# A change to a kernel

A Trainium2 kernel in Tile. Each change is traced through the code before it is run; then its result is given, and at the end why.

## The inputs

From the reference program:

~~~python
D_MODEL = 1024
BATCH = 1
SEQ = 512
DEPTH = 2
N_A_LAYERS = DEPTH // 2
N_B_LAYERS = DEPTH - N_A_LAYERS
A_HEADS = 8
A_HEAD_DIM = 128
A_WIDTH = A_HEADS * A_HEAD_DIM
A_CONV = 4
A_CHUNK = 64
B_HEADS = 16
B_GROUPS = 2
B_HPG = B_HEADS // B_GROUPS
B_HEAD_DIM = 64
B_WIDTH = B_HEADS * B_HEAD_DIM
N_BRANCH = 3
L_CMP = 32
CMP_STRIDE = 16
CMP_HIDDEN = 256
L_SLC = 64
N_SEL = 16
WINDOW = 512
Q_BLOCK = 64
NUM_BUCKETS = 32
MAX_DISTANCE = 128
EPS = 1e-6
NEG_INF = -1e30
SEL_BOOST = 1e9
kernel_name = "yoco_deltanet_nsa_hybrid"
_drawn_inputs = setup_inputs
def setup_inputs(seed: int = 0) -> dict:
    key = jax.random.key(seed)
    ks = jax.random.split(key, 24)
    f32 = jnp.float32
    def nrm(k, shape, scale):
        return jax.random.normal(k, shape, f32) * scale
    a_cols = 4 * A_WIDTH + 2 * A_HEADS
    b_cols = 4 * B_WIDTH + N_BRANCH * B_HEADS
    dt = jnp.exp(jax.random.uniform(ks[9], (N_A_LAYERS, A_HEADS), f32, math.log(1e-3), math.log(1e-1)))
    return {
        "x": nrm(ks[0], (BATCH, SEQ, D_MODEL), 1.0),
        "c": nrm(ks[1], (BATCH, D_MODEL), 1.0),
        "rel_bias": nrm(ks[2], (NUM_BUCKETS, B_HEADS), 0.3),
        "ada_w": nrm(ks[3], (DEPTH, D_MODEL, 3 * D_MODEL), 0.5 * D_MODEL ** -0.5),
        "ada_b": nrm(ks[4], (DEPTH, 3 * D_MODEL), 0.02),
        "norm_g": 1.0 + nrm(ks[5], (DEPTH, D_MODEL), 0.02),
        "a_in_w": nrm(ks[6], (N_A_LAYERS, D_MODEL, a_cols), D_MODEL ** -0.5),
        "a_conv_w": nrm(ks[7], (N_A_LAYERS, A_CONV, 3 * A_WIDTH), A_CONV ** -0.5),
        "a_A_log": jnp.log(jax.random.uniform(ks[8], (N_A_LAYERS, A_HEADS), f32, 1.0, 16.0)),
        "a_dt_bias": dt + jnp.log(-jnp.expm1(-dt)),
        "a_onorm_g": 1.0 + nrm(ks[10], (N_A_LAYERS, A_HEAD_DIM), 0.02),
        "a_out_w": nrm(ks[11], (N_A_LAYERS, A_WIDTH, D_MODEL), A_WIDTH ** -0.5),
        "kv_norm_g": 1.0 + nrm(ks[12], (D_MODEL,), 0.02),
        "kv_w": nrm(ks[13], (D_MODEL, 6 * B_GROUPS * B_HEAD_DIM), D_MODEL ** -0.5),
        "cmp_pos_k": nrm(ks[14], (L_CMP, B_HEAD_DIM), 0.1),
        "cmp_pos_v": nrm(ks[15], (L_CMP, B_HEAD_DIM), 0.1),
        "cmp_k_w1": nrm(ks[16], (L_CMP * B_HEAD_DIM, CMP_HIDDEN), (L_CMP * B_HEAD_DIM) ** -0.5),
        "cmp_k_w2": nrm(ks[17], (CMP_HIDDEN, B_HEAD_DIM), CMP_HIDDEN ** -0.5),
        "cmp_v_w1": nrm(ks[18], (L_CMP * B_HEAD_DIM, CMP_HIDDEN), (L_CMP * B_HEAD_DIM) ** -0.5),
        "cmp_v_w2": nrm(ks[19], (CMP_HIDDEN, B_HEAD_DIM), CMP_HIDDEN ** -0.5),
        "b_in_w": nrm(ks[20], (N_B_LAYERS, D_MODEL, b_cols), D_MODEL ** -0.5),
        "b_out_w": nrm(ks[21], (N_B_LAYERS, B_WIDTH, D_MODEL), B_WIDTH ** -0.5),
        "final_g": 1.0 + nrm(ks[22], (D_MODEL,), 0.02),
    }
def setup_inputs(seed=0):
    import zlib
    import numpy as np
    out = dict(_drawn_inputs(seed))
    spreads = {}
    factors = {'rel_bias': 6.507,
     'ada_b': 3.477,
     'norm_g': 7.825,
     'a_onorm_g': 8.0,
     'kv_norm_g': 8.0,
     'cmp_pos_k': 8.0,
     'cmp_pos_v': 8.0,
     'cmp_k_w1': 5.271,
     'cmp_k_w2': 5.335,
     'final_g': 2.826}
    for name, (base, spread) in spreads.items():
        noise = np.random.default_rng([zlib.crc32(name.encode()), seed]).standard_normal(out[name].shape)
        drawn = base * np.exp(spread * noise) if base else spread * noise
        out[name] = __import__('jax').numpy.asarray(drawn.astype(out[name].dtype))
    for name, factor in factors.items():
        out[name] = (out[name] * factor).astype(out[name].dtype)
    return out
~~~

## The kernel

This version passes the check below. Parts that the changes do not touch are left out, as marked.

~~~python
from contextlib import ExitStack
from functools import partial
import numpy as np
import concourse.bass as bass
import concourse.tile as tile
from concourse import mybir
from concourse._compat import with_exitstack
F32 = mybir.dt.float32
F32R = mybir.dt.float32r
BF = mybir.dt.bfloat16
AF = mybir.ActivationFunctionType
ALU = mybir.AluOpType
AX = mybir.AxisListType
P = 128
T = 512
KT = 8
EPS = 1e-6
CST = {}
def _consts():
    parts = []
    def add(name, a):
        a = np.asarray(a, np.float32).reshape(P, -1)
        off = sum(x.shape[1] for x in parts)
        parts.append(a)
# ... lines 25 to 35 left out
def V(ap, off, dims):
    return bass.AP(tensor=ap.tensor, offset=ap.offset + off, ap=[list(ap.ap[0])] + [list(d) for d in dims])
def bc(ap, n):
    return ap.unsqueeze(len(ap.shape)).to_broadcast(list(ap.shape) + [n])
@with_exitstack
def tile_hybrid_trunk(ctx: ExitStack, tc: tile.TileContext, A, out, dbg=None):
    nc = tc.nc
    dbg = dbg or {}
    def pool(name, bufs, space=None):
        kw = {} if space is None else {"space": space}
        return ctx.enter_context(tc.tile_pool(name=name, bufs=bufs, **kw))
    cp = pool("const", 1)
    big = pool("big", 1)
    wp = pool("wp", 2)
    tp = pool("tmp", 11)
    pd = pool("psd", 2, bass.MemoryType.PSUM)
    pm = pool("psm", 3, bass.MemoryType.PSUM)
    dr = pool("scr", 1, bass.MemoryType.DRAM)
    def dump(name, ap):
        if name in dbg:
            nc.sync.dma_start(dbg[name], ap)
# ... lines 57 to 60 left out
    def tt(eng, o, a, b, op):
        eng.tensor_tensor(out=o, in0=a, in1=b, op=op)
    def act(o, i, fn=AF.Copy, **kw):
        nc.scalar.activation(o, i, fn, **kw)
    def tmp(name, shape=(P, T), dt=F32):
        return tp.tile(list(shape), dt, name=name, tag="t")
# ... lines 67 to 70 left out
    def arena(tag, name, dt=F32):
        return big.tile([P, 4096], dt, name=name, tag=tag)
    def by8(t):
        return t.rearrange("p (k t) -> p k t", k=8)
    def by84(t):
        return t.rearrange("p (h n f) -> p h n f", h=8, n=4)
    ident = cp.tile([P, P], F32, name="ident")
    ones = cp.tile([P, P], F32, name="ones")
    colp = cp.tile([P, A["cols"].shape[1]], F32, name="colp")
    rows = cp.tile([P, 16], F32, name="rows")
    pos = cp.tile([P, 2, 16], F32, name="pos")
    w2 = cp.tile([P, 2, 2, 64], F32, name="w2")
    rbt = cp.tile([33, 16], F32, name="rbt")
    nc.sync.dma_start(colp, A["cols"])
    nc.vector.memset(ones, 1.0)
    class Shared:
        def __init__(self, name):
            self.t, self.o = cp.tile([P, 1920], F32, name=name, tag="phase"), 0
# ... lines 89 to 107 left out
    epst = cp.tile([P, 1], F32, name="epst")
    nc.vector.memset(epst, EPS)
    arenas = {t: arena(t, "ar" + t) for t in "AKNYX"}
    V_ = big.tile([P, 4096], F32, name="arV", tag="V")
    arenas["V"] = V_
    def load_w(src):
        raw = wp.tile([P, KT, P], F32, name="wraw", bufs=3)
        nc.sync.dma_start(raw, src)
        return raw
    def split_w(raw, on_pool=4, parts=None, split=False, src=None):
        hi, lo = parts or (wp.tile([P, KT, P], F32R, name=n, bufs=3) for n in ("whi", "wlo"))
        if src is not None:
            act(hi, raw)
            act(lo, hi.bitcast(F32), scale=-1.0)
            nc.gpsimd.dma_start(lo, src, accum_op=ALU.add)
            return hi, lo
        q = 2 if split else KT
        act(hi[:, :q], raw[:, :q])
        if split:
            nc.vector.tensor_copy(hi[:, q:], raw[:, q:])
        h = KT - on_pool
        if split:
            tt(nc.vector, lo[:, :2], raw[:, :2], hi[:, :2].bitcast(F32), ALU.subtract)
            tt(nc.vector, lo[:, 2:h], raw[:, 2:h], hi[:, 2:h].bitcast(F32), ALU.subtract)
        elif h:
            tt(nc.vector, lo[:, :h], raw[:, :h], hi[:, :h].bitcast(F32), ALU.subtract)
        if h < KT:
            tt(nc.gpsimd, lo[:, h:], raw[:, h:], hi[:, h:].bitcast(F32), ALU.subtract)
        return hi, lo
    def dense_steps(src, xh, xl, name, on_pool=4, raw=None, parts=None, tag="d", done=None, ahead=True, adds=False):
        raw = raw if raw is not None else load_w(src)
        if ahead:
            yield None
        wh, wl = split_w(raw, on_pool, parts, src=src if adds else None)
        if ahead:
            yield None
        ps = (pd if tag == "d" else pm).tile([P, T], F32, name=name, tag=tag)
        for k in range(KT):
            nc.tensor.matmul(ps, wh[:, k], xh[:, k], start=(k == 0), stop=False)
            yield ps
            nc.tensor.matmul(ps, wl[:, k], xh[:, k], start=False, stop=False)
            yield ps
            nc.tensor.matmul(ps, wh[:, k], xl[:, k], start=False, stop=(k == KT - 1))
            if k == KT - 1 and done:
                done(ps)
            yield ps
    def gate_steps(src, xh, xl, name, done):
        raw = load_w(src)
        yield None
        w = wp.tile([P, KT, P], F32R, name="whi", bufs=3)
        act(w[:, :, 0:64], raw[:, :, 0:64])
        tt(nc.vector, w[:, :, 64:128], raw[:, :, 0:64], w[:, :, 0:64].bitcast(F32), ALU.subtract)
        yield None
        ps = pd.tile([P, T], F32, name=name, tag="d")
        for k in range(KT):
            for x in (xh, xl):
                nc.tensor.matmul(ps, w[:, k], x[:, k], start=(k == 0 and x is xh), stop=(k == KT - 1 and x is xl))
                if k == KT - 1 and x is xl:
                    done(ps)
                yield ps
    def dense(*a, **kw):
        for ps in dense_steps(*a, ahead=False, **kw):
            pass
        return ps
    todo, later, clock = [], [], [0]
    def after(n, f):
        later.append((clock[0] + n, f))
# ... lines 175 to 183 left out
    chain = []
    class Ahead:
        def __init__(self, steps, early=False):
            self.steps, self.n, self.stage, self.i, self.early = steps, 0, 0, len(chain), early
            chain.append(self)
        def go(self, stage):
            while self.stage < stage:
                next(self.steps)
                self.stage += 1
        def __iter__(self):
            return self
        def __next__(self):
            self.go(2)
            self.n += 1
            near, far = (chain[self.i + i] if self.i + i < len(chain) else None for i in (1, 2))
            if self.n == 2 and near:
                near.go(2)
            if self.n == 4 and far:
                far.go(2 if far.early else 1)
            if self.n == 6 and self.i + 3 < len(chain):
                if chain[self.i + 3].early:
                    chain[self.i + 3].go(1)
            return next(self.steps)
    def fill(n):
        while n > 0 and todo:
            if next(todo[0], None) is None:
                todo.pop(0)
# ... lines 211 to 213 left out
    def residual(wsrc, h_, l_, gate, xin, xout, name, after, tags="dddddddd"):
        sums = []
        def done(j, ps):
# ... lines 217 to 221 left out
            else:
                sums.append(sq)
            after(j)
        return [dense_steps(wsrc[j], h_, l_, f"{name}{j}", tag=tags[j], done=partial(done, j)) for j in range(3, KT)], sums, done
    nsmall = [0]
    def rsqrt(dst, src, scale):
        nsmall[0] += 1
        shape = list(src.shape)
        x = tp.tile(shape, F32, name=f"nx{nsmall[0]}", tag="nx", bufs=2)
        w = tp.tile(shape, F32, name=f"nw{nsmall[0]}", tag="nw", bufs=2)
        ts(nc.vector, x, src, scale, EPS)
# ... lines 233 to 235 left out
        for _ in range(3):
            stt(w, dst, -0.5, dst, ALU.mult, ALU.mult)
            tt(nc.vector, w, w, x, ALU.mult)
            stt(dst, w, 1.5, dst, ALU.add, ALU.mult)
    mod = cp.tile([P, 2, 24], F32, name="mod")
    csil = cp.tile([P, 8], F32, name="csil")
    act(csil, c_col, AF.Exp, scale=-1.0)
    nc.vector.tensor_scalar_add(csil, csil, 1.0)
    nc.vector.reciprocal(csil, csil)
    tt(nc.vector, csil, csil, c_col, ALU.mult)
    scb = cp.tile([P, KT, 32], F32, name="scb", tag="scb")
    nc.vector.tensor_copy(scb, bc(csil, 32))
    part, due, loaded = [None], [], []
    pieces = iter(range(32))
    def ada_end():
        while loaded:
            loaded.pop(0)()
        while due:
            due.pop(0)()
    def ada_piece(space=None):
        i = next(pieces)
        while due:
            due.pop(0)()
        q, k = i // 4, i % 4 * 2
        l, q = ((0, 4), (0, 5), (1, 2), (1, 3), (1, 0), (1, 1), (1, 4), (1, 5))[q]
        if space is None:
            w = wp.tile([P, 2, T], F32, name=f"aw{i}", tag="wraw", bufs=3)
        else:
            w = space[:, i % 2 * 1024:][:, :1024].rearrange("p (a f) -> p a f", a=2)
        nc.sync.dma_start(w, A["ada_w"][l, q][:, k:k + 2])
        def add():
            if k == 0:
                part[0] = tp.tile([P, T], F32, name=f"ap{i}", tag="ap", bufs=1) if space is None else space[:, 2048:][:, :T]
            for e in range(2):
                c = csil[:, k + e:k + e + 1]
                if k + e == 0:
                    act(part[0], w[:, e], scale=c)
                else:
                    stt(part[0], w[:, e], c, part[0], ALU.mult, ALU.add)
            if k == 6:
                due.append(partial(finish, part[0]))
        def finish(part):
            ps = bank(f"as{i}")
            for j in range(4):
                nc.tensor.transpose(ps[:, j], part[:, j * P:(j + 1) * P], ident)
            m = mod[:, l, 4 * q:4 * q + 4]
            nc.vector.tensor_reduce(out=m, in_=ps, axis=AX.X, op=ALU.add)
            tt(nc.vector, m, m, adab[:, l, 4 * q:4 * q + 4], ALU.add)
        while loaded:
            loaded.pop(0)()
        loaded.append(add)
    xT = by8(arenas["A"])
    xsrc = A["xT"].rearrange("(k p) t -> p k t", p=P)
    spaces = [arena(t, f"as{t}") for t in ("xh", "xl")]
    wk = [arenas[t].rearrange("p (k c) -> p k c", k=KT) for t in "XV"]
    chunks = [spaces[k // 4][:, k % 4 * 1024:][:, :1024].rearrange("p (k f) -> p k f", k=KT) for k in range(KT)]
    for k in range(KT):
        nc.sync.dma_start(chunks[k], A["ada_s"][k])
        if k == 0:
# ... lines 295 to 300 stand in the diff
        act(r, r, AF.Exp, scale=-0.5)
        return r
    gs = cp.tile([P, 2, KT], F32, name="gs")
    kT = by8(arenas["K"])
    xh, xl = by8(arena("N", "xsh", F32R)), by8(arena("Y", "xsl", F32R))
    open_ps = [(pd if i < 2 else pm).tile([P, T], F32, name=f"pc{i}", tag="d" if i < 2 else "s") for i in range(4)]
    acc = tmp("rs0acc")
    order = lambda *e: tc.manual_schedule(engines={getattr(mybir.EngineType, n) for n in e})
    ordered = ExitStack()
    ordered.enter_context(order("PE"))
    adab1 = cp.tile([P, 8], F32, name="adab1")
    nc.vector.tensor_scalar_add(adab1, adab[:, 0, 8:16], 1.0)
    def square(k):
        sq = acc if k == 0 else tmp(f"rs0sq{k}")
        act(sq, xT[:, k], AF.Square)
        if k:
            tt(nc.vector, acc, acc, sq, ALU.add)
    sums0 = {}
    def gain_sums(k):
        with tc.high_priority(offset=200):
            ps = pm.tile([P, P], F32, name=f"gain{k}", tag="m")
            for i in range(KT):
                g = i % 4
                nc.tensor.matmul(ps[32 * g:32 * g + 32], scb[:, i], chunks[k][:, i], start=(i < 4), stop=(i >= 4), tile_position=(0, 32 * g))
            sums0[k] = tmp(f"gainp{k}", (P, P))
            act(sums0[k], ps)
    def gain(k):
        with tc.high_priority(offset=200):
            ps = pm.tile([P, P], F32, name=f"gainc{k}", tag="m")
            nc.tensor.transpose(ps, sums0[k], ident)
            g = gs[:, 0, k:k + 1]
            nc.vector.tensor_reduce(out=g, in_=V(ps, 0, [[32, 4]]), axis=AX.X, op=ALU.add)
            nc.vector.tensor_scalar(out=g, in0=g, scalar1=adab1[:, k:k + 1], scalar2=normg[:, 0, k:k + 1], op0=ALU.add, op1=ALU.mult)
            act(xh[:, k], xT[:, k], scale=g)
            stt(xl[:, k], xT[:, k], g, xh[:, k].bitcast(F32), ALU.mult, ALU.subtract)
    parts0 = {}
    def key_weights(k):
        if k % 2 == 0:
            parts0[k] = [wp.tile([P, 2, T], F32R, name=n, bufs=3) for n in ("whi", "wlo")]
        hi, lo = (t[:, k % 2] for t in parts0[k - k % 2])
# ... lines 341 to 346 stand in the diff
        hi, lo = key_weights(k)
        if k + 1 < KT:
            gain_sums(k + 1)
        for i, (w, x) in enumerate(((hi, xh), (lo, xh), (hi, xl))):
            for c, ps in enumerate(open_ps):
                nc.tensor.matmul(ps, w[:, c * P:(c + 1) * P], x[:, k], start=(i == 0 and k == 0), stop=(i == 2 and k == KT - 1))
            if i == 0 and k + 1 < KT:
                gain(k + 1)
        for j in ((), (), (0,), (1, 2), (3, 4), (5, 6, 7), (), ())[k]:
            square(j)
        if k == 5:
# ... lines 358 to 369 stand in the diff
        nc.sync.dma_start(t, A[n])
    cw = convw[:, 0:8]
    edge, bsum = cp.tile([P, 8, 3], F32, name="edge"), cp.tile([P, 8], F32, name="bsum")
    tt(nc.vector, edge[:, :, 1], cw[:, :, 0], cw[:, :, 1], ALU.add)
    tt(nc.vector, edge[:, :, 0], edge[:, :, 1], cw[:, :, 2], ALU.add)
    nc.vector.tensor_copy(edge[:, :, 2], cw[:, :, 0])
    tt(nc.vector, bsum, edge[:, :, 0], cw[:, :, 3], ALU.add)
    def taps(ct, dst, src):
        act(dst, src, scale=convw[:, ct, 3:4])
        for k in range(3):
# ... lines 380 to 395 stand in the diff
            ps = pm.tile([P, T], F32, name=f"shift{i}", tag="m")
            for k in range(KT):
                g = k % 4
                nc.tensor.matmul(ps[32 * g:32 * g + 32], scb[:, k], shw[i][:, k], start=(k < 4), stop=(k >= 4), tile_position=(0, 32 * g))
            sums0[i] = tmp(f"shiftp{i}")
            act(sums0[i], ps)
    def shift(i):
        with tc.high_priority(offset=200):
            ps = bank(f"shiftc{i}")
            for j in range(4):
                nc.tensor.transpose(ps[:, j], sums0[i][:, j * P:(j + 1) * P], ident)
            m = mod[:, 0, 4 * i:4 * i + 4]
            nc.vector.tensor_reduce(out=m, in_=V(ps, 0, [[P, 4], [32, 4]]), axis=AX.X, op=ALU.add)
            tt(nc.vector, m, m, adab[:, 0, 4 * i:4 * i + 4], ALU.add)
# ... lines 410 to 438 stand in the diff
        for i in range(4):
            h = 4 * half + i
            ready(16 + h)
            sq.append(tmp(f"sq{src.name}{h}"))
            act(sq[i], src[:, h], AF.Square)
        return sq
    def sumsq_part(sq, ps, half):
        for i in range(4):
            nc.tensor.matmul(ps[32 * i:32 * i + 32], C("sel32").rearrange("p (j c) -> p j c", j=2)[:, half], sq[i],
                             start=(half == 0), stop=(half == 1), tile_position=(0, 32 * i))
    def sumsq_cols(ps, dst, name, between=0, also=()):
        sr = tmp("ssr" + name)
        act(sr, ps)
        for f in also:
            f()
        fill(between)
        ps = bank("sst" + name)
        for n in range(4):
            nc.tensor.transpose(ps[:, n], sr[:, n * P:(n + 1) * P], ident)
        for j in range(2):
            nc.vector.tensor_copy(dst[:, 4 * j:4 * j + 4], V(ps, j, [[32, 4], [P, 4]]))
    def tbl(name):
        return ta(8, 4)
    vN = by84(arenas["V"])
    vT = {}
    silu, silu_at = {}, {}
    def ready(ct):
        while todo and (ct not in silu or clock[0] < silu_at[ct] + 26):
            fill(3)
        settle(silu[ct])
    def conv_steps(ct, dst, on_pool, adds=False, first=False):
        def taps_of(ps):
            act(dst, ps, scale=convw[:, ct, 3:4])
            for k in range(3):
                s = 3 - k
                stt(dst[:, s:], ps[:, :T - s], convw[:, ct, k:k + 1], dst[:, s:], ALU.mult, ALU.add)
        def done(ps):
            if first:
                with tc.high_priority(offset=800):
                    taps_of(ps)
            else:
                taps_of(ps)
            silu[ct] = lambda: act(dst, dst, AF.Silu)
            silu_at[ct] = clock[0]
            after(22, silu[ct])
        return dense_steps(A["wA"][ct], xh, xl, f"pc{ct}", on_pool, done=done, adds=adds)
    def run(steps):
        for _ in steps:
            pass
    def with_pieces(steps):
        for i, s in enumerate(steps):
            if i == 13:
                ada_piece()
            yield s
        ada_piece()
    def value(h):
        vT[h] = tmp(f"vT{h}")
        steps = conv_steps(8 + h, vT[h], 8, adds=True, first=h < 3)
        yield from steps if h < 4 else with_pieces(steps)
    def value_rows(h):
        ready(8 + h)
        ps = bank(f"vt{h}")
        for n in range(4):
            nc.tensor.transpose(ps[:, n], vT[h][:, n * P:(n + 1) * P], ident)
        for n in range(4):
            act(vN[:, h, n], ps[:, n], scale=rkb[:, h, n:n + 1])
    zT = by8(arenas["X"])
    zslot = lambda h: (h + 4) % 8
    qT = xT
    def gate_proj(h):
        def done(ps):
            act(zT[:, zslot(h)], ps, AF.Silu)
# ... lines 511 to 523 stand in the diff
        yield None
        w0[j] = split_w(raw, src=A["wO"][j])
        yield None
# ... lines 527 to 532 stand in the diff
    psab = pm.tile([P, T], F32, name="psab", tag="m")
    for k in range(KT):
        g = k % 4
        nc.tensor.matmul(psab[32 * g:32 * g + 32], wab[:, k], xT[:, k], start=(k < 4), stop=(k >= 4), tile_position=(0, 32 * g))
    abp = tmp("abp")
    act(abp, psab)
    taps(7, kT[:, 7], kn[7])
    fill(4)
    ps = bank("psab2")
    for n in range(4):
        nc.tensor.transpose(ps[:, n], abp[:, n * P:(n + 1) * P], ident)
    abt = ta(16, 4)
    beta, gg, tx, te, tu = tbl("beta"), tbl("gg"), tbl("tx"), tbl("te"), tbl("tu")
    egc, gcc, erest, egl = tbl("egc"), tbl("gcc"), tbl("erest"), tbl("egl")
    fl = lambda a: a.rearrange("p h n -> p (h n)")
    ksq = by8(arenas["V"])
    def bias_of_keys(i):
        ps = pm.tile([P, T], F32, name=f"bk{i}", tag="m")
        for k in range(KT):
            g = k % 4
            nc.tensor.matmul(ps[32 * g:32 * g + 32], shb[:, k], wk[i][:, k], start=(k < 4), stop=(k >= 4), tile_position=(0, 32 * g))
        part = tmp(f"bkp{i}")
        nc.vector.tensor_copy(part, ps)
        return part
    def keys(i, part):
        h = slice(4 * i, 4 * i + 4)
        ps = bank(f"bkc{i}")
        for j in range(4):
            nc.tensor.transpose(ps[:, j], part[:, j * P:(j + 1) * P], ident)
        nc.vector.tensor_reduce(out=bk[:, h], in_=V(ps, 0, [[P, 4], [32, 4]]), axis=AX.X, op=ALU.add)
        tt(nc.vector, edge[:, h], edge[:, h], bc(bk[:, h], 3), ALU.mult)
        tt(nc.vector, kT[:, h, 0:3], kT[:, h, 0:3], edge[:, h], ALU.subtract)
        tt(nc.vector, bsum[:, h], bsum[:, h], bk[:, h], ALU.mult)
        for h in range(4 * i, 4 * i + 4):
            act(kT[:, h], kT[:, h], AF.Silu, bias=bsum[:, h:h + 1])
            if h == 4 * i + 3:
                for j in range(4 * i, h + 1):
                    act(ksq[:, j], kT[:, j], AF.Square)
    with tc.high_priority(offset=400):
        nc.vector.tensor_reduce(out=abt, in_=V(ps, 0, [[1, 16], [P, 4], [32, 4]]), axis=AX.X, op=ALU.add)
        tt(nc.vector, tx, abt[:, 8:16], bc(rows[:, 8:16], 4), ALU.add)
        stt(te, tx, -1.0, tx, ALU.mult, ALU.max)
        act(te, te, AF.Exp, scale=-1.0)
        act(beta, abt[:, 0:8], AF.Exp, scale=-1.0)
        nc.vector.tensor_scalar_add(tu, te, 1.0)
        act(gg, tu, AF.Ln)
        stt(te, tu, -1.0, te, ALU.add, ALU.subtract)
        nc.vector.reciprocal(tu, tu)
        tt(nc.vector, te, te, tu, ALU.mult)
        tt(nc.vector, gg, gg, te, ALU.subtract)
        stt(gg, tx, 0.0, gg, ALU.max, ALU.add)
        stt(gg, gg, -1.0, bc(nA, 4), ALU.mult, ALU.mult)
        nc.vector.tensor_scalar_add(beta, beta, 1.0)
        nc.vector.reciprocal(beta, beta)
        dump("beta", beta)
        dump("g", gg)
    with tc.high_priority(offset=400):
        part0 = bias_of_keys(0)
    fill(4)
    with tc.high_priority(offset=400):
# ... lines 593 to 595 left out
    with tc.high_priority(offset=400):
        psg = pm.tile([P, 4, 32], F32, name="psg", tag="m")
        for i, m in enumerate((C("cum"), C("cumc"), C("rest"), ones)):
# ... lines 599 to 602 left out
    with tc.high_priority(offset=400):
# ... lines 604 to 616 left out
    arenas["N"] = arena("N", "arN2")
    Nm = by84(arenas["N"])
    def decay_prep(h, low):
        e, src = Nm[:, h], bank(f"gb{h}{low}", "s" if low else "m")
        for n in range(4):
            q = 4 * h + n
            nc.tensor.matmul(src[:, n], pick[:, q:q + 1].to_broadcast([96, P]), gb, start=True, stop=True)
        tt(nc.vector, e, src, bc(gcc[:, h], P), ALU.subtract)
# ... lines 625 to 628 left out
    pss = pm.tile([P, T], F32, name="ssk", tag="m")
    for h in range(8):
        with tc.high_priority(offset=400):
# ... lines 632 to 638 left out
    with tc.high_priority(offset=400):
# ... lines 640 to 651 left out
    dump("kT", kT)
    Y = by84(arenas["Y"])
    inv, late_v = arenas["X"], arenas["V"]
    y = arenas["Y"]
# ... lines 656 to 658 left out
    for h in range(8):
        with tc.high_priority(offset=400):
            ps = bank(f"kk{h}", "s")
            for n in range(4):
                kc = kT[:, h, n * P:(n + 1) * P]
# ... lines 664 to 672 left out
    with tc.high_priority(offset=400):
# ... lines 674 to 700 left out
    Y4 = Y.rearrange("p h n f -> p (h n) f")
    Yd = NI.rearrange("p (q f) -> p q f", f=32)
    with tc.high_priority(offset=400):
# ... lines 704 to 712 left out
    pss = pm.tile([P, T], F32, name="ssq", tag="s")
    nc.gpsimd.memset(arenas["Y"][:, :2560], 0.0)
    nc.gpsimd.memset(arenas["Y"][:, 2560:], 0.0)
    blk = [(slice(64 * p, 64 * p + 32), slice(64 * p + 32, 64 * p + 64)) for p in range(2)]
    lo, hi = slice(0, 64), slice(64, 128)
    at = lambda ps, r, i, n: ps[r, 4 * i + n]
# ... lines 719 to 721 left out
    def double():
        for G in range(2):
            ps = pm.tile([P, 16, 32], F32, name=f"dbl{G}", tag="s")
            t2.append(tmp(f"t2{G}", (P, 16, 32)))
            for p, (a, b) in enumerate(blk):
# ... lines 727 to 733 left out
        for G in range(2):
            s4 = slice(4 * G, 4 * G + 4)
            ps = pm.tile([P, 16, 32], F32, name=f"dbx{G}", tag="m")
            for p, (a, b) in enumerate(blk):
# ... lines 738 to 742 left out
            nc.vector.tensor_copy(Y[blk[1][0], s4, :, blk[1][1]], four(ps[blk[1][0]]))
            nc.vector.tensor_copy(X[b, s4, :, 0:32], four(ps[b]))
            nc.vector.tensor_copy(Y[a, s4, :, b], four(ps[a]))
            fill(18)
        for G in range(2):
            for j in range(2):
                ps = pm.tile([64, 2, 4, 64], F32, name=f"dbm{G}{j}", tag="s")
                t3.append(tmp(f"t3{G}{j}", (64, 2, 4, 64)))
                for i, h, n in hn[G][8 * j:8 * j + 8]:
                    nc.tensor.matmul(ps[:, i % 2, n], Nm[hi, h, n, lo], Y[hi, h, n, hi], start=True, stop=True, tile_position=(64, 0))
                nc.vector.tensor_copy(t3[-1], ps)
            fill(8 if G == 0 else 4)
        for G in range(2):
            for j in range(2):
# ... lines 757 to 763 left out
                nc.vector.tensor_copy(Y[lo, h0:h0 + 2, :, hi], ps)
                fill(4)
    dump("Y", Y)
    def attn(G):
        hs = range(4 * G, 4 * G + 4)
        for h in hs:
            ready(16 + h)
            ps = bank(f"qk{h}")
            for n in range(4):
                nc.tensor.matmul(ps[:, n], kT[:, h, n * P:(n + 1) * P], qT[:, h, n * P:(n + 1) * P], start=True, stop=True)
            tt(nc.vector, At[:, h], ps, At[:, h], ALU.mult)
    S = cp.tile([P, 8, P], F32, name="S", tag="S")
    sso = tbl("sso")
    junk = ta(P)
    first = partial(tc.high_priority, offset=600)
    def scan_step(n, G, f, mid=()):
# ... lines 780 to 783 left out
        if n < 3:
            psk = bank(f"kt{n}{G}")
            for i, h in enumerate(hs):
                nc.tensor.transpose(psk[:, i], kT[:, h, c], ident)
            kd = tmp(f"kd{n}{G}", (P, 4, P))
            with first():
                tt(nc.vector, kd, psk, bc(erest[:, sl4, n], P), ALU.mult)
        if n > 0:
            psa, psq = bank(f"ks{n}{G}", "s"), bank(f"qs{n}{G}", "s")
            for i, h in enumerate(hs):
                nc.tensor.matmul(psa[:, i], kT[:, h, c], S[:, h], start=True, stop=True)
            for i, h in enumerate(hs):
                nc.tensor.matmul(psq[:, i], qT[:, h, c], S[:, h], start=True, stop=True)
            r = tmp(f"r{n}{G}", (P, 4, P))
            with first():
                for i, h in enumerate(hs):
# ... lines 800 to 803 left out
            if n < 3:
                tt(nc.gpsimd, S[:, sl4], S[:, sl4], bc(egl[:, sl4, n], P), ALU.mult)
# ... lines 806 to 808 left out
        for i, h in enumerate(hs):
            nc.tensor.matmul(psv[:, i], Y[:, h, n], r[:, i], start=True, stop=True)
        vp = tmp(f"vp{n}{G}", (P, 4, P))
        with first():
            nc.vector.tensor_copy(vp, psv)
        fill(f[1])
        if n > 0:
            for i, h in enumerate(hs):
                act(vN[:, h, n], psq[:, i], scale=egc[:, h, n:n + 1])
        if n < 3:
            psu = bank(f"su{n}{G}", "s")
            for i, h in enumerate(hs):
                nc.tensor.matmul(psu[:, i], kd[:, i], vp[:, i], start=True, stop=True)
            with first():
# ... lines 823 to 827 left out
        for i, h in enumerate(hs):
# ... lines 829 to 833 left out
        for i, h in enumerate(hs):
            act(junk, vN[:, h, n], AF.Square, accum_out=sso[:, h, n:n + 1])
        fill(f[2])
    def scan_norm(G, n0, n1):
# ... lines 838 to 842 left out
        for n in range(n0, n1):
            if G:
                tt(nc.vector, vN[:, sl4, n], vN[:, sl4, n], bc(rs[:, :, n - n0], P), ALU.mult)
# ... lines 846 to 849 left out
        ps = bank(f"oT{n}{G}")
# ... lines 851 to 871 left out
    for j in range(2):
        nc.gpsimd.dma_start(oneh[j], A["oneh"][:, 320 * j:320 * j + 320])
    x1 = by8(arenas["K"])
    x1d = dr.tile([KT, P, T], F32, name="x1d")
    sh, sl = by8(arena("A", "sh", F32R)), by8(arena("N", "sl", F32R))
# ... lines 877 to 881 left out
    with tc.high_priority(offset=300):
# ... lines 883 to 889 left out
        act_order.close()
        fill(13)
        for n in range(4):
            scan_step(n, 0, (5, 8, 10))
            if n % 3 == 0:
                sumsq_part(squares(qT, n // 3), pss, n // 3)
# ... lines 896 to 912 left out
        y1 += [by8(arena("xh", "yh", F32R)), by8(arena("xl", "yl", F32R))]
        for n in range(4):
            scan_split(n, 0)
        tiles, sums, x1_done = residual(A["wO"], *y1, mod[:, 0, 16:24], lambda j: x1[:, j], lambda j: x1[:, j], "x1", after_x1, "ddsddddd")
        p0 = []
        def some(j, ks, c, stop):
            wh, wl = w0[j]
            for k in ks:
                nc.tensor.matmul(p0[j][:, c], wh[:, k], y1[0][:, k, c], start=(k == 0), stop=False)
                yield 1
                nc.tensor.matmul(p0[j][:, c], wl[:, k], y1[0][:, k, c], start=False, stop=False)
                yield 1
                nc.tensor.matmul(p0[j][:, c], wh[:, k], y1[1][:, k, c], start=False, stop=stop and k == KT - 1)
                yield 1
        every, most, rest = slice(0, T), slice(0, 2 * P), slice(2 * P, T)
        todo += outs[:2]
        scan_step(2, 1, (2, 10, 2), [lambda: bias_windows(oneh)])
        scan_norm(1, 0, 2)
        def early_chunks():
# ... lines 932 to 935 left out
            todo.extend(some(j, range(4, 8), most, False) for j in range(2))
            todo.append(outs[2])
# ... lines 938 to 946 left out
        tiles = [Ahead(t) for t in tiles]
        for j in range(3):
            run(some(j, range(4, 8), rest, True))
            if j == 0:
                tiles[0].go(2)
# ... lines 952 to 955 left out
    dump("x1", x1)
    rs1, rs1l = tmp("rs1"), tmp("rs1l")
    rs1p = pm.tile([P, T], F32, name="rs1p", tag="m")
    h1h, h1l = by8(arena("xh", "h1h", F32R)), by8(arena("xl", "h1l", F32R))
    def modulated(k):
        tt(nc.vector, x1[:, k], x1[:, k], rs1p, ALU.mult)
        g, b = gs[:, 1, k:k + 1], mod[:, 1, k:k + 1]
        h = pm.tile([P, T], F32, name=f"h1{k}", tag="m")
# ... lines 964 to 966 left out
    NK = 128 + 32 + T + T
    kc = big.tile([P, 2, 2, NK], F32R, name="kc", tag="V")
    tk = [tmp(f"tk{i}", (P, 2, 256)) for i in range(2)]
    vb = cp.tile([P, 2, 4, P], F32, name="vb", tag="S")
    zsl = by8(arenas["Y"])
# ... lines 972 to 974 left out
    def w1_load(i, c4, dst):
        if dst is None:
            w1[i, c4] = flat(load_w(A["w1"][i, c4]))
        else:
            w1[i, c4] = dst
            tc.keep_in_program_order(nc.sync.dma_start(dst.rearrange("p (k f) -> p k f", k=KT), A["w1"][i, c4]))
# ... lines 981 to 998 left out
    def shared(j):
        def done(ps):
            if j < 2:
# ... lines 1002 to 1005 left out
                for g in range(2):
                    tt(nc.gpsimd, blk[j][:, :, 32 * g:32 * g + 31], V(tk[j], 256 * g, [[1, 16], [8, 31]]), bc(pos[:, j], 31), ALU.add)
                    nc.vector.memset(blk[j][:, :, 32 * g + 31], 0.0)
            elif j in (2, 4):
                off = 160 if j == 2 else 672
                tt(nc.vector, ps, ps, rs1, ALU.mult)
                key_rows(ps, slice(off, off + T))
# ... lines 1013 to 1019 left out
        return dense_steps(A["wKV"][j], sh, sl, f"kv{j}", 8, tag="s" if j == 2 else "d", done=done)
# ... lines 1021 to 1025 left out
    pta, ptb = by8(arena("A", "pta")), by8(arena("N", "ptb"))
    sbx = arenas["X"].rearrange("p (a b) -> p a b", b=1024)
# ... lines 1028 to 1039 left out
    wB = A["wB"]
    yf = by8(arenas["K"])
    qs, zs, pts, pcs, heads = {}, {}, {}, [], {}
    def query_b(pr):
        def done(ps):
            for e in range(2):
                q = tp.tile([P, T], F32R, name=f"qs{pr}{e}", tag="t")
# ... lines 1047 to 1050 left out
        return dense_steps(wB[4 * pr], h1h, h1l, f"q{pr}", done=done)
    def gate_b(pr, b):
        def done(ps):
# ... lines 1054 to 1059 left out
        return dense_steps(wB[4 * pr + 1 + b], h1h, h1l, f"z{pr}{b}", done=done)
    class Head:
        def __init__(self, h):
# ... lines 1063 to 1065 left out
            for a in range(4):
                nc.sync.dma_start(self.th[32 * a:32 * a + 32], bass.AP(tensor=row.tensor, offset=row.offset + 127 - 32 * a, ap=[[639, 32], [1, T]]))
# ... lines 1068 to 1070 left out
        def score(self, qb, lo, n, name):
            ps = pm.tile([P, T], F32, name=f"{name}{self.h}{qb}", tag="s")
# ... lines 1073 to 1077 left out
        def softmax(self, qb):
# ... lines 1079 to 1084 left out
            bw = th[:, T - n:]
# ... lines 1086 to 1102 left out
            for i, (src, lo, hi) in enumerate(pieces):
                acc = m(2) if i == len(pieces) - 1 else m(3)
                biased(ss[:, lo:hi], src, bw[:, lo:hi], acc, init)
# ... lines 1106 to 1128 left out
    def attend(pr, br, zi):
        g = pr // 4
        po = pm.tile([P, T], F32, name=f"o{pr}{br}", tag="m")
# ... lines 1132 to 1145 left out
    def branch_sum(pr, pct, last):
        z0 = yf[:, pr]
        po = pm.tile([P, T], F32, name=f"oc{pr}", tag="m")
# ... lines 1149 to 1156 left out
    of = arenas["X"].rearrange("p (n c) -> p n c", n=4)
# ... lines 1158 to 1168 left out
    def to_rows(j, n0, n1):
# ... lines 1170 to 1177 left out
        rows_due.append(turned)
    def turn_rows():
        while rows_due:
            rows_due.pop(0)()
    def x2_done(j, ps, n0, n1):
# ... lines 1183 to 1185 left out
        stt(x2[j][:, c], ps[:, c], mod[:, 1, 16 + j:17 + j], xin1[j][:, c], ALU.mult, ALU.add)
# ... lines 1187 to 1196 left out
    def x2_steps(j, parts=None):
        xin1[j] = tmp(f"xj{j}")
        nc.sync.dma_start(xin1[j], x1d[j])
        yield from dense_steps(wP[j], *y2, f"x2{j}", tag="ddsssddd"[j], parts=parts, done=lambda ps: x2_done(j, ps, 0, 4))
    wP = A["wP"]
    last = []
    def early():
        y2.extend([by8(arena("xh", "y2h", F32R)), by8(arena("xl", "y2l", F32R))])
        for j in range(6):
            y_split(j)
        last.extend(Ahead(x2_steps(j)) for j in range(3))
        for j in range(3):
            for _ in range(18):
                next(last[j])
                yield 1
    def x2_halves():
        w, ps = {}, {}
        for n0 in (0, 2):
            c = slice(n0 * P, n0 * P + 2 * P)
            for j in late:
                if n0 == 0:
                    xin1[j] = tmp(f"xj{j}")
                    nc.sync.dma_start(xin1[j], x1d[j])
                    w[j] = split_w(load_w(wP[j]))
                    ps[j] = (pd if j < 7 else pm).tile([P, T], F32, name=f"x2{j}", tag="d" if j < 7 else "s")
# ... lines 1222 to 1232 left out
    rf = cp.tile([P, 4], F32, name="rf")
    def finish_rows(n0):
        s = slice(n0, n0 + 2)
        ps = pm.tile([P, 4], F32, name=f"ssf{n0}", tag="m")
# ... lines 1237 to 1246 left out
        for n in (n0, n0 + 1):
# ... lines 1248 to 1250 left out
            for i, c in enumerate((slice(0, 512), slice(512, 1024))):
# ... lines 1252 to 1266 left out
    with ordered:
        onesr, parts = tmp("onesr", (P, P), F32R), []
        act(onesr, ones)
        for i, s in enumerate((acc, sq)):
# ... lines 1271 to 1273 left out
            parts.append((h, l))
        pss = pm.tile([P, T], F32, name="x1ss", tag="s")
        kv = [Ahead(shared(j)) for j in range(6)]
        pg = {}
        gates_b = Ahead(gate_steps(A["wB"][32], h1h, h1l, "pg", lambda ps: pg.update(ps=ps)))
        q_first = Ahead(query_b(0))
        jobs = [[Ahead(t) for t in ([query_b(pr + 1)] if pr < 7 else []) + [gate_b(pr, b) for b in range(3)]] for pr in range(8)]
# ... lines 1281 to 1284 left out
        stt(gs[:, 1], mod[:, 1, 8:16], 1.0, normg[:, 1], ALU.add, ALU.mult)
        for i, (h, l) in enumerate(parts):
# ... lines 1287 to 1291 left out
        for c4 in range(2):
            for i in range(2):
                w1_load(i, c4, arenas["X"][:, 1024 * (2 * c4 + i):][:, :1024])
        w1_load(0, 2, arenas["Y"][:, 3072:])
# ... lines 1296 to 1300 left out
        for i in range(2):
            w1_load(i, 3, arenas["X"][:, 1024 * i:][:, :1024])
# ... lines 1303 to 1311 left out
        ps = pg["ps"]
# ... lines 1313 to 1343 left out
        for i in range(len(units) + LAG):
            if i < len(units):
                pr, e, qb = units[i]
                if i % 8 == 0:
                    todo.extend(jobs[pr])
                    todo.extend([early()] if pr == 7 else [])
                    if i == 0:
                        fill(14)
                if i % 4 == 0:
                    heads[2 * pr + e] = Head(2 * pr + e)
                heads[2 * pr + e].softmax(qb)
                fill(share[qb])
            if i >= LAG:
                pr, e, qb = units[i - LAG]
                heads[2 * pr + e].turn(qb)
# ... lines 1359 to 1371 left out
        spare = arena("V", "wx", F32R).rearrange("p (s k f) -> p s k f", s=4, k=KT)
        for j in (3, 4):
            last.append(Ahead(x2_steps(j, (spare[:, 2 * j - 6], spare[:, 2 * j - 5]))))
# ... lines 1375 to 1379 left out
        for t in last[:4]:
            run(t)
            if len(rows_due) > 2:
                rows_due.pop(0)()
        for _ in range(10):
            next(last[4])
        rows_due.pop(0)()
        run(last[4])
        rows_due.pop(0)()
        x2_halves()
_NAMES = ("xT", "ident", "cst", "cols", "rows", "ada_w", "ada_s", "wab", "wA", "wS", "wO", "rb", "oneh", "wKV", "pos", "w2", "w1", "wB", "wP")
# ... lines 1391 to 1401 left out
def pack(I):
    f = lambda n: np.asarray(I[n])
    col = lambda a: a.reshape(-1, P).T
# ... lines 1405 to 1407 left out
    order = np.concatenate([aw[:, 1024:2048], aw[:, 2048:3072], aw[:, 0:1024], aw[:, 3072:4096]], 1)
# ... lines 1409 to 1418 left out
    for p in range(8):
        bcols.append(bw[:, P * p:P * p + P])
        for b in range(3):
            o = 1024 * (b + 1) + P * p
            bcols.append(bw[:, o:o + P])
    bg = np.zeros((1024, P), np.float32)
    bg[:, :48] = bw[:, 4096:]
    bcols.append(bg)
    big = np.full((1, 16), 1e30, np.float32)
    pos = [f(n).reshape(16, P).T for n in ("cmp_pos_k", "cmp_pos_v")]
    w1 = [f(n).reshape(4, 4, P, 256).transpose(0, 2, 1, 3).reshape(4, P, KT, P) for n in ("cmp_k_w1", "cmp_v_w1")]
    w2 = [f(n).reshape(2, P, 64).transpose(1, 0, 2) for n in ("cmp_k_w2", "cmp_v_w2")]
    A = {
        "xT": f("x")[0].T, "ident": np.eye(P), "cst": _CONST, "cols": cols,
        "rows": np.concatenate([f("a_A_log")[0], f("a_dt_bias")[0]]),
        "ada_w": f("ada_w").reshape(2, KT, P, 6, T).transpose(0, 3, 2, 1, 4),
        "ada_s": f("ada_w")[0, :, 1024:2048].reshape(KT, P, KT, P).transpose(2, 1, 0, 3),
        "wab": ab.reshape(KT, P, 32).transpose(1, 0, 2),
        "wA": wt(order), "wS": order[:, :512].reshape(KT, P, T), "wO": wt(f("a_out_w")[0]),
# ... lines 1438 to 1441 left out
    return {k: np.ascontiguousarray(A[k], dtype=np.float32) for k in _NAMES}
def kernel(**inputs):
    import concourse.bacc as bacc
    from concourse.bass_utils import run_bass_kernel_spmd
# ... lines 1446 to 1450 left out
    out = nc.dram_tensor("out_0_dram", (1, T, 1024), F32, kind="ExternalOutput").ap()
# ... lines 1452 to 1455 left out
~~~

## The check

Each version is built for the chip and then run in the instruction-level simulator with its race detector on. The run must end, and the outputs must be finite and agree with the reference within bounds. A version can fail by a data race, a semaphore race, a deadlock, NaN or inf, wrong values, a read of memory that it has not written, or a refusal by the build. The simulator fills memory that was never written with NaN and refuses most reads of bytes that still belong to an earlier tile. Tile gives a tile its slot at its first write; tiles of one tag take their slots in the order in which the code first writes them, while other ready work may be reordered; a deadlock over slots is found when the kernel is built.

## Change 1, to the kernel above

~~~diff
--- before.py
+++ after.py
@@ -295,6 +295,9 @@
             nc.sync.dma_start(ident, A["ident"])
         nc.sync.dma_start(xT[:, k], xsrc[:, k])
         nc.sync.dma_start(wk[0][:, k], A["wS"][k])
+    raws = [wk[1][:, :, h * P:(h + 1) * P] for h in range(4)]
+    for h in range(4):
+        nc.sync.dma_start(raws[h], A["wA"][4 + h])
     def rows_rstd(ps, name):
         r = tmp(name)
         act(r, ps, AF.Ln, bias=epst, scale=1.0 / 1024)
@@ -341,6 +344,9 @@
         act(hi, wk[0][:, k])
         tt(nc.gpsimd if k % 2 else nc.vector, lo, wk[0][:, k], hi.bitcast(F32), ALU.subtract)
         return hi, lo
+    keyw = {}
+    def key_split(h):
+        keyw[h] = split_w(raws[h - 4], src=A["wA"][h])
     gain_sums(0)
     gain(0)
     for k in range(KT):
@@ -358,12 +364,11 @@
             ps0 = pm.tile([P, T], F32, name="rs0ps", tag="m")
             nc.tensor.matmul(ps0, ones, acc, start=True, stop=True)
             rs0 = rows_rstd(ps0, "rs0")
+        if k in (4, 6, 7):
+            key_split({4: 4, 6: 5, 7: 6}[k])
     shw = [arena(t, f"sh{t}").rearrange("p (k f) -> p k f", k=KT) for t in ("xh", "xl")]
-    raws = []
-    for h in range(4):
-        raws.append(wk[1][:, :, h * P:(h + 1) * P])
-        nc.sync.dma_start(raws[h], A["wA"][4 + h])
-        for k in range(0, KT, 2) if h < 2 else ():
+    for h in range(2):
+        for k in range(0, KT, 2):
             nc.sync.dma_start(shw[h][:, k:k + 2], A["ada_w"][0, h][:, k:k + 2])
     nc.sync.dma_start(rows, A["rows"].partition_broadcast(P))
     for t, n in ((cst, "cst"), (wab, "wab"), (rbt, "rb"), (pos, "pos"), (w2, "w2")):
@@ -380,16 +385,16 @@
             s = 3 - k
             stt(dst[:, s:], src[:, :T - s], convw[:, ct, k:k + 1], dst[:, s:], ALU.mult, ALU.add)
     kn = {}
-    def key(h, *between):
-        between = list(between)
-        if h < 4:
-            ps = open_ps[h]
-        else:
-            for i, ps in enumerate(dense_steps(None, xsh, xsl, f"pc{h}", 2, raw=raws[h - 4], ahead=False)):
-                if i % 12 == 11 and between:
-                    between.pop(0)()
+    def key(h):
+        ps = open_ps[h]
         kn[h] = tmp(f"kn{h}")
         tt(nc.vector, kn[h], ps, rs0, ALU.mult)
+    def key_products(h, ks):
+        if ks[0] == 0:
+            open_ps.append(pd.tile([P, T], F32, name=f"pc{h}", tag="d"))
+        for k in ks:
+            for w, x, i in ((0, xsh, 0), (0, xsl, 1), (1, xsh, 2)):
+                nc.tensor.matmul(open_ps[h], keyw[h][w][:, k], x[:, k], start=(k == 0 and i == 0), stop=(k == KT - 1 and i == 2))
     xsh, xsl = xh, xl
     def shift_sums(i):
         with tc.high_priority(offset=200):
@@ -410,29 +415,10 @@
     def shifted(i):
         for k in range(4 * i, 4 * i + 4):
             act(xT[:, k], xT[:, k], AF.Identity, scale=gs[:, 0, k:k + 1], bias=mod[:, 0, k:k + 1])
+    def shifted_parts(i):
+        for k in range(4 * i, 4 * i + 4):
             act(xh[:, k], xT[:, k])
             tt(nc.gpsimd if k % 2 else nc.vector, xl[:, k], xT[:, k], xh[:, k].bitcast(F32), ALU.subtract)
-    for h in range(4):
-        key(h)
-    for k in range(KT):
-        tt(nc.gpsimd, xT[:, k], xT[:, k], rs0, ALU.mult)
-    key(4, partial(shift_sums, 0), partial(shift, 0))
-    taps(0, kT[:, 0], kn[0])
-    taps(1, kT[:, 1], kn[1])
-    key(5, partial(shift_sums, 1), partial(shift, 1))
-    xh, xl = by8(arena("xh", "xh", F32R)), by8(arena("xl", "xl", F32R))
-    shifted(0)
-    taps(2, kT[:, 2], kn[2])
-    taps(3, kT[:, 3], kn[3])
-    shifted(1)
-    key(6)
-    key(7)
-    for h in range(4, 7):
-        taps(h, kT[:, h], kn[h])
-    dump("h", xT)
-    arenas["Y"] = arena("Y", "arY2")
-    shb = cp.tile([P, KT, 32], F32, name="shb", tag="scb")
-    nc.vector.tensor_copy(shb, bc(mod[:, 0, 0:8], 32))
     bk = cp.tile([P, 8], F32, name="bk")
     def squares(src, half):
         sq = []
@@ -511,13 +497,11 @@
         steps = dense_steps(A["wA"][24 + h], xh, xl, f"pz{h}", 8, done=done, adds=True)
         return steps if h < 4 else with_pieces(steps)
     def query(h):
-        steps = conv_steps(16 + h, qT[:, h], 0, adds=h > 1, first=h == 3)
+        steps = conv_steps(16 + h, qT[:, h], 0, adds=True, first=h == 3)
         return steps if h < 4 else with_pieces(steps)
-    act_order = ExitStack()
-    act_order.enter_context(order("Activation"))
     for f, heads in ((query, (0, 1, 2)), (gate_proj, (0, 1, 2)), (query, (3,)), (value, (0,)), (gate_proj, (3,)), (value, (1, 2, 3)), (query, (4, 5, 6, 7)), (value, (4, 5, 6, 7)),
                      (gate_proj, (4, 5, 6, 7))):
-        todo += [Ahead(f(h), early=f is not query or h > 1) for h in heads]
+        todo += [Ahead(f(h), early=True) for h in heads]
     w0 = {}
     def ahead_x1(j):
         raw = load_w(A["wO"][j])
@@ -527,6 +511,47 @@
         p0.append((pd if j < 2 else pm).tile([P, T], F32, name=f"x1{j}", tag="d" if j < 2 else "s"))
         yield from some(j, range(4), every, False)
     outs = [Ahead(ahead_x1(j), early=True) for j in range(3)]
+    act_order = ExitStack()
+    act_order.enter_context(order("Activation"))
+    near, far = range(4), range(4, 8)
+    with order("DVE"):
+        for h in range(4):
+            key(h)
+        for k in range(KT):
+            tt(nc.gpsimd, xT[:, k], xT[:, k], rs0, ALU.mult)
+        key_products(4, near)
+        taps(0, kT[:, 0], kn[0])
+        shift_sums(0)
+        taps(1, kT[:, 1], kn[1])
+        key_products(4, far)
+        key_split(7)
+        shift(0)
+        key(4)
+        taps(2, kT[:, 2], kn[2])
+        key_products(5, near)
+        shifted(0)
+        shift_sums(1)
+        xh, xl = by8(arena("xh", "xh", F32R)), by8(arena("xl", "xl", F32R))
+        shifted_parts(0)
+        taps(3, kT[:, 3], kn[3])
+        key_products(5, far)
+        shift(1)
+        key(5)
+        chain[0].go(2)
+        shifted(1)
+        key_products(6, range(KT))
+        shifted_parts(1)
+        key(6)
+        chain[1].go(2)
+        taps(4, kT[:, 4], kn[4])
+        key_products(7, range(KT))
+        key(7)
+        taps(5, kT[:, 5], kn[5])
+        taps(6, kT[:, 6], kn[6])
+    dump("h", xT)
+    arenas["Y"] = arena("Y", "arY2")
+    shb = cp.tile([P, KT, 32], F32, name="shb", tag="scb")
+    nc.vector.tensor_copy(shb, bc(mod[:, 0, 0:8], 32))
     fill(7)
     nA = cp.tile([P, 8], F32, name="nA")
     act(nA, rows[:, 0:8], AF.Exp)
~~~

### Trace

1. The diff in order, no judgement.
 - `raws` and its four loads move ahead of the key loop. They fill `wk[1]` (arena V) with `A["wA"][4..7]`.
 - New `keyw` and `key_split(h)`: tags whi/wlo, with an accumulating DMA from GpSimd.
 - Splits of 4, 5, 6 follow k = 4, 6, 7 of the key loop. The `shw` loads get their own loop.
 - `key` loses its dense branch. `key_products` adds PSUM tiles of tag d, appended to `open_ps`.
 - `shifted` is cut in two: `shifted_parts` writes `xh`/`xl`.
 - The key/shift block, including `xh, xl = by8(arena("xh", ...)), by8(arena("xl", ...))`, moves below the building of `todo` and `outs`, under `order("DVE")`.
 - `query` always uses `adds=True`, and every `Ahead` of the `todo +=` line is early.
 - `chain[0].go(2)` and `chain[1].go(2)` stand inside the moved block.
 - `dump`, `arY2` and `shb` move after it.

2. `raws[h]` is `wk[1][:, :, h*P:(h+1)*P]`, loaded from `wA[4+h]`. `key_split(4)` uses `raws[0]` with src `wA[4]`, and `key_split(7)` uses `raws[3]` with `wA[7]`. The indices agree. The write of `lo` is `act(lo, hi.bitcast(F32), scale=-1.0)`, then the DMA add from GpSimd. The Trainium skill's DMA page ties accumulate and cast to the GpSimd path, and that is where this DMA is issued.

3. Are three whi slots enough? First writes run A0, A2, A4, K4, A6, K5, K6, K7, then chain 0, 1, 2.
 - K4 takes A0's slot, free after the k=1 matmuls.
 - A6 takes A2's, free after k=3; K5 takes A4's, free after k=5.
 - K6 takes A6's. Its split follows the k=7 matmuls in the code.
 - K7 comes after `key_products(4, far)`, the last read of K4.
 - chain[0] comes after `key_products(5, far)`, and chain[1] after `key_products(6, ...)`.
 - chain[2] starts in `fill`, at its fourth step, when K7 has been used.
 Each slot is 8*128 = 2*512 = 1024 elements for both shapes. No cycle arises here.

4. PSUM tag d has two buffers. `open_ps[0]` and `[1]` are read by `key(0)` and `key(1)`; pc4 and pc5 then take the slots. pc6 follows `key(4)` and pc7 follows `key(5)`. The appends give indices 4, 5, 6, 7 in step with h, because only `ks[0] == 0` appends. Flags: start at k=0, i=0 and stop at k=7, i=2, so each tile has one group of 24 matmuls. This is sound.

5. Is `xh` overwritten while the shift weights still lie under tags xh and xl? `shift_sums(0)` and `shift_sums(1)` both stand before `shifted_parts(0)`, the first writer of the new tiles. `shift(0)` gives `mod[:, 0, 0:4]` before `shifted(0)`, and `shift(1)` gives columns 4 to 7 before `shifted(1)`. The rs0 multiplication of `xT` also precedes both. The order is right.

6. Which `xh` do the queued projections hold? `todo += [Ahead(f(h), early=True) for h in heads]` calls `f(h)` at once.
 - `query(h)` is a plain function. It calls `conv_steps`, which ends in `return dense_steps(A["wA"][ct], xh, xl, ...)`. A generator body is lazy, but its arguments are evaluated at the call.
 - `gate_proj(h)` is plain too: `steps = dense_steps(A["wA"][24 + h], xh, xl, ...)`.
 - `value(h)` contains `yield from`, so its `conv_steps` call is deferred and sees the later binding.
 When `todo` is built, `xh, xl` still mean `by8(arena("N", "xsh", F32R)), by8(arena("Y", "xsl", F32R))`. The rebinding is now further down. Before the change it stood above the list.

7. So eight queries and eight gates multiply by the tiles `xsh` and `xsl` of tags N and Y: the input scaled by `gs`, without `rs0` and without the shift. Those values would already be wrong. The life of the two tiles must be followed as well.

8. `big` has one buffer per tag. Tag Y next holds `arY2`; tag N next holds `arN2`, written by `decay_prep` through `Nm[:, h]`. A new tile gets the slot only when the old one is released, and that release depends on all its accessors. These now include the matmuls of `query(4..7)` and `gate_proj(4..7)`.

9. Where do those matmuls stand? `todo` has 24 products for each of 24 projections before `outs`, 576 in all, and the gates 4..7 are last. The printed fills ahead of `decay_prep` are `fill(7)`, `fill(4)`, `fill(4)`; some lines are left out. But the printed `squares(qT, n // 3)` first calls `ready(16 + h)` for heads 4 to 7 at n = 3 of the scan, after `double()` and the inversion. That code already has PE matmuls reading the new tiles, such as `nc.tensor.matmul(ps[:, i % 2, n], Nm[hi, h, n, lo], Y[hi, h, n, hi], ...)`.

10. Can the scheduler pull the late projections forward to free N and Y? `ordered.enter_context(order("PE"))` keeps PE in program order. The `Nm`/`Y` matmuls precede the late gate matmuls. They need `arN2` and `arY2` written; those writes need `xsh` and `xsl` released; the release needs the gate matmuls, which are behind on PE. The cycle is closed on every schedule.

11. The remaining new places: `outs` comes from the generator `ahead_x1` and binds late. `chain[0].go(2)` on the `adds` path issues only a load, two ScalarE ops and the DMA, so the DVE order is not involved. `shb` reads `mod[:, 0, 0:8]`, complete by then. Nothing further is found.

12. Ranking: the stale binding of step 6 has two effects. Wrong values need a run, whereas the slot cycle on N and Y is met while the kernel is built, so it comes first. Forecast: the build should report a deadlock over the slots of N or Y. Less likely, if the old tiles were let go earlier, it would be a read of another tile's bytes or wrong values.

Verdict before the run: it deadlocks (chance of passing: 3 in 100).

### Result

The version deadlocked.

~~~text
DeadlockException: Deadlock detected!
Tile phb_3436 (needed by I-3437, InstMemset from kernel.py::1285) is waiting for a slot of tag 'phase' of pool 'const' (bufs=1); all of that tag's slots are held by pha_84.
Tile arN2_861 (needed by I-879, InstTensorTensor from kernel.py::62) is waiting for a slot of tag 'N' of pool 'big' (bufs=1); all of that tag's slots are held by xsh_133.
Tile gb3True_910 (needed by I-911, InstMatmult from kernel.py::648) is waiting for a slot of tag 's' of pool 'psm' (bufs=3); all of that tag's slots are held by gb0True_874, gb1True_886, gb2True_898.
Tile wraw_1240 (needed by I-1241, InstDMACopy from kernel.py::115) is waiting for a slot of tag 'wraw' (without tag= or offset=, a tile's tag is its name) of pool 'wp' (bufs=3); all of that tag's slots are held by wraw_1066, wraw_869, wraw_983.
If the tiles on a line above must be live at the same time, raise bufs= for their tag or give some of them another tag.
  line 1477, in kernel: with tile.TileContext(nc, schedule_with_timeline_sim=True) as tc:
~~~

## Trying a fix

Steps 6 to 10 found this: queries and gates hold the old xh, xl. The message's arN2_861, needed by I-879 in tag N (bufs=1), waits for xsh_133. The new pair must be bound before todo is built, yet after xsh, xsl save the old one.

~~~diff
--- before.py
+++ after.py
@@ -397,4 +397,5 @@
                 nc.tensor.matmul(open_ps[h], keyw[h][w][:, k], x[:, k], start=(k == 0 and i == 0), stop=(k == KT - 1 and i == 2))
     xsh, xsl = xh, xl
+    xh, xl = by8(arena("xh", "xh", F32R)), by8(arena("xl", "xl", F32R))
     def shift_sums(i):
         with tc.high_priority(offset=200):
@@ -532,5 +533,4 @@
         shifted(0)
         shift_sums(1)
-        xh, xl = by8(arena("xh", "xh", F32R)), by8(arena("xl", "xl", F32R))
         shifted_parts(0)
         taps(3, kT[:, 3], kn[3])
~~~

All queued projections now read the shifted pair, and xsh and xsl end with key_products(7). The earlier tile calls take no slot: shifted_parts(0) still makes the first write, after both shift_sums. No new tile is added. The remaining risk is a second fault that the deadlock hid, in the DVE and Activation orders or the three whi slots; the count of those slots showed no cycle, so a pass is likely. Chance of passing: 86 in 100.

The patched version passed the check.

The run confirms the patch in the simulator, with the pair bound early; it was not run on a chip. The patch cures the fault and gives up no overlap or part of the change. The cause's "must be bound before todo is built" is too strong: `query` and `gate_proj` could instead read the names late, as `value` does through its `yield from`. The two hunks are one move and were tested together.

## Why change 1 failed

An argument of a plain function call is evaluated at the call, and a generator's body only at its first `next`. That rule is Python's, and it decides which tiles the queued steps hold. One slot per tag comes from `big = pool("big", 1)`, and the fixed PE order from `order("PE")`. Before the change the rebinding stood above the `todo` list, so both kinds of function saw the new pair.

On a chip. The build stops while the instructions are being ordered, so no program exists and nothing reaches a chip.

The trace in hindsight. The forecast of the trace was right. Step 6 decided it, by separating plain functions, which bind `xh` at the call, from `value`, whose body is deferred; steps 8 to 10 carried that to the slot of tag N and the fixed PE order. The recounts hold: 24 projections of 24 products give 576, and each whi slot holds 1024 elements.

Step 10 argued with the later `Nm`/`Y` matmuls, while PE already stops at an earlier `gb` matmul, likely behind the same wait for tag N. Step 9 partly rested on left-out lines between the printed fills. The message settles the slot of N; it does not list Y. The wrong projection inputs of step 7 were never run on their own; the patched version lacks them, since the same move gives the queries and gates the shifted pair.

To carry over. When code that rebinds a tile name moves below the building of a list of deferred steps, check for each step function whether it is a generator or a plain function that reads the name at the call. A step that reads it at the call computes on the old tile, whose values may be wrong. Then check whether the old tile, now read late, keeps a slot that a newer tile of its tag needs before those late reads can run.
